# A change to a kernel

A Trainium2 kernel in raw Bass. Each change is traced through the code before it is run; then its result is given, and at the end why.

## The inputs

From the reference program:

~~~python
D_MODEL = 2048
BATCH = 1
SEQ = 512
DEPTH = 1
DEC_BATCH = 8
DEC_SEQ = 8
PAST_LEN = 4096
PAGE_SIZE = 128
CONV_DIM = D_MODEL
CONV_WIDTH = 3
GLA_HEADS = 4
GLA_DK_TOT = D_MODEL // 2
GLA_DV_TOT = D_MODEL
GLA_DK = GLA_DK_TOT // GLA_HEADS
GLA_DV = GLA_DV_TOT // GLA_HEADS
GLA_RANK = 16
GLA_TAU = 16.0
GLA_CHUNK = 64
NORM_EPS = 1e-6
SPLITS = (D_MODEL, D_MODEL, CONV_DIM, CONV_DIM, CONV_DIM, CONV_DIM,
          GLA_DK_TOT, GLA_DK_TOT, GLA_DV_TOT, GLA_DV_TOT, GLA_RANK)
IN_WIDTH = 2 * D_MODEL + 4 * CONV_DIM + 2 * GLA_DK_TOT + 2 * GLA_DV_TOT + GLA_RANK
kernel_name = "hybrid_shortconv_gla_step"
_drawn_inputs = setup_inputs
def setup_inputs(seed: int = 0) -> dict:
    key = jax.random.key(seed)
    ks = jax.random.split(key, 16)
    f32 = jnp.float32
    x_prompt = jax.random.normal(ks[0], (BATCH, SEQ, D_MODEL), f32)
    x_sample = jax.random.normal(ks[1], (DEC_BATCH, DEC_SEQ, D_MODEL), f32)
    state_conv = jax.random.normal(ks[2], (DEPTH, DEC_BATCH, CONV_WIDTH - 1, CONV_DIM), f32)
    state_gla = 0.5 * jax.random.normal(ks[3], (DEPTH, DEC_BATCH, GLA_HEADS, GLA_DK, GLA_DV), f32)
    norm_g = 1.0 + 0.02 * jax.random.normal(ks[4], (DEPTH, D_MODEL), f32)
    w_in = jax.random.normal(ks[5], (DEPTH, D_MODEL, IN_WIDTH), f32) * D_MODEL ** -0.5
    conv_w = jax.random.normal(ks[6], (DEPTH, CONV_WIDTH, CONV_DIM), f32) * CONV_WIDTH ** -0.5
    w_alpha2 = jax.random.normal(ks[7], (DEPTH, GLA_RANK, GLA_DK_TOT), f32) * GLA_RANK ** -0.5
    b_alpha = 0.01 * jax.random.normal(ks[8], (DEPTH, GLA_DK_TOT), f32)
    gla_norm_g = 1.0 + 0.02 * jax.random.normal(ks[9], (DEPTH, GLA_DV), f32)
    w_branch_a = jax.random.normal(ks[10], (DEPTH, CONV_DIM, D_MODEL), f32) * CONV_DIM ** -0.5
    w_branch_b = jax.random.normal(ks[11], (DEPTH, GLA_DV_TOT, D_MODEL), f32) * GLA_DV_TOT ** -0.5
    w_out = jax.random.normal(ks[12], (DEPTH, D_MODEL, D_MODEL), f32) * D_MODEL ** -0.5
    final_norm_g = 1.0 + 0.02 * jax.random.normal(ks[13], (D_MODEL,), f32)
    return {"x_prompt": x_prompt, "x_sample": x_sample, "state_conv": state_conv,
            "state_gla": state_gla, "norm_g": norm_g, "w_in": w_in, "conv_w": conv_w,
            "w_alpha2": w_alpha2, "b_alpha": b_alpha, "gla_norm_g": gla_norm_g,
            "w_branch_a": w_branch_a, "w_branch_b": w_branch_b, "w_out": w_out,
            "final_norm_g": final_norm_g}
def setup_inputs(seed=0):
    import zlib
    import numpy as np
    out = dict(_drawn_inputs(seed))
    spreads = {}
    factors = {'b_alpha': 8.0, 'gla_norm_g': 8.0, 'final_norm_g': 2.773}
    for name, (base, spread) in spreads.items():
        noise = np.random.default_rng([zlib.crc32(name.encode()), seed]).standard_normal(out[name].shape)
        drawn = base * np.exp(spread * noise) if base else spread * noise
        out[name] = __import__('jax').numpy.asarray(drawn.astype(out[name].dtype))
    for name, factor in factors.items():
        out[name] = (out[name] * factor).astype(out[name].dtype)
    return out
~~~

## The kernel

This version passes the check below. Parts that the changes do not touch are left out, as marked.

~~~python
from contextlib import ExitStack
import concourse.bass as bass
from concourse import mybir
ALU = mybir.AluOpType
ACT = mybir.ActivationFunctionType
AX_X = mybir.AxisListType.X
F32 = mybir.dt.float32
F32R = mybir.dt.float32r
U8 = mybir.dt.uint8
P = 128
EPS = 1e-6
TAU = 16.0
LEVELS = [64, 32, 16, 8, 4, 2, 1]
NLEVEL = len(LEVELS) + 1
STEPS = ["k"] * 2 + ["q"] * 2 + ["v"] * 4
NSTEP = len(STEPS)
NHALF = 2 * NSTEP
GATE_UNITS = 8
AT_LOGITS = 0
AT_MASKS = 3
AT_KD = (7, 8)
AT_KEYS = 10
AT_LEVEL = (8, 9, 10, 11, 12, 13, 14, 15)
# ... lines 24 to 30 stand in the diff
RING = 3
SOURCE = ("a11", "a21", "a11", "a12", "a21", "a12", "a22")
SLOTS = (("y11", 0, 1, "y21", 2, "y22", 3),
         ("y12", "y11", 0, 1, "y21", 2, "y22"),
         (3, "y12", "y11", 0, 1, "y21", 2),
         ("y22", 3, "y12", "y11", 0, 1, "y21"))
AHEAD = ((4, 6), (4, 6))
SPLITS = ({-35: 4, -21: 6, -4: 0, 4: 1, 6: 2, 8: 3, 10: 5},
          {-35: 4, -21: 6, -4: 0, 4: 1, 6: 2, 8: 3, 10: 5})
FIRST = [(kind, m) for m in range(8) for kind in ("c", "x", "b", "g")]
FIRST += [("o", m) for m in range(8)]
FIRST += [("ga", m) for m in range(GATE_UNITS // 2, 8)] + [("gb", m) for m in range(8)]
PAIRS_G, PAIRS_B, PAIRS_O = len(FIRST), 8, 8
U_X = 4 * 8
PAIR_A, PAIR_B, PAIR_C = PAIRS_G, PAIRS_G + PAIRS_B, PAIRS_G + 2 * PAIRS_B
NPAIR = PAIR_C + PAIRS_O
A_PAIRS = (1, 2, 3, 4, 5, 6, 7, 0)
MADE = 3
WAY = {2: 3, 1: 4, 5: 5, 3: 6, 6: 7}
SPLIT_WAY = (4, 2)
C_HI = ((2, 0, 3, 7), (4, 1, 0, 7), (5, 0, 7, 8), (6, 1, 7, 8), (6, 2, 7, 8), (8, 3, 0, 8), (8, 4, 7, 8), (10, 5, 0, 8),
        (11, 6, 0, 8))
C_LO = ((2, 0, 3, 7), (4, 1, 0, 7), (5, 0, 7, 8), (6, 1, 7, 8), (7, 2, 7, 8), (8, 3, 0, 8), (9, 4, 7, 8), (10, 5, 0, 8),
        (11, 6, 0, 8))
PLACES, AWAY = 3, 5
SLOTS_S = 4
NG = NPAIR * NPROD
LAST_ORDER = (0, 1, 2, 4, 5, 3, 6)
def hybrid_kernel(nc, x_prompt, x_sample, state_conv, state_gla, norm_g, w_in, conv_w, w_alpha2,
                  b_alpha, gla_norm_g, w_branch_a, w_branch_b, w_out, final_norm_g,
                  const_f32,
                  y_prompt, y_sample, new_conv_prompt, new_gla_prompt, new_conv_sample, new_gla_sample):
    D = x_prompt.shape[2]
    TP = x_prompt.shape[1]
    NS, LS = x_sample.shape[0], x_sample.shape[1]
    TS = NS * LS
    T = TP + TS
    H, DK, DV = state_gla.shape[2:]
    RANK = w_alpha2.shape[1]
    KT = D // P
    NT = TP // P
    KK, VV = DK // P, DV // P
    CH = KT // H
    UNIT = KT * P
    LR_LO = 32
    G_S = TP // 2
    KH = KT // 2
    SCALED_BY_DVE, SCALED_BY_ACT = (3, 0, 1), (4, 2)
    HALF = T // 2
    LAST = T - P
# ... lines 81 to 85 left out
    c_k = c_q + H * DK
    c_v = c_k + H * DK
    c_gg = c_v + H * DV
    c_lr = c_gg + H * DV
# ... lines 90 to 106 left out
    with ctx:
# ... lines 108 to 262 left out
        v_turned, v_saved = sem("v_turned"), sem("v_saved")
        v2_hi, v2_ready = sem("v2_hi"), sem("v2_ready")
        q_set = sem("q_set")
        key_hi, kd_hi, seq_kd, seq_mm, seq_upd = sem("key_hi"), sem("kd_hi"), sem("seq_kd"), sem("seq_mm"), sem("seq_upd")
        st_in = [sem(f"st_in{n}") for n in range(SLOTS_S // 2)]
        st_out = [sem(f"st_out{n}") for n in range(SLOTS_S)]
        inter_saved, chunk_mm, chunk_sq, chunk_state, sp_out = (
            sem(n) for n in ("inter_saved", "chunk_mm", "chunk_sq", "chunk_state", "sp_out"))
        ssq_ready, mean_mm, reps_set, o_ready = sem("ssq_ready"), sem("mean_mm"), sem("reps_set"), sem("o_ready")
        o_out, extra_out = [sem(f"o_out{n}") for n in range(2)], sem("extra_out")
        z_ready, z_out, o_in, c_in = sem("z_ready"), sem("z_out"), [sem(f"o_in{n}") for n in range(2)], sem("c_in")
        tail_ready, tail_turned, tail_saved, tail_out = (
            sem(n) for n in ("tail_ready", "tail_turned", "tail_saved", "tail_out"))
        piece_in = {"a11": [sem(f"a11_in{n}") for n in range(2)], "a22": [sem(f"a22_in{n}") for n in range(2)],
                    "a21": [sem("a21_in")] * 2, "a12": [sem("a12_in")] * 2}
        PER_BUF = {"a11": 2, "a22": 2, "a21": 1, "a12": 1}
        w_sum, part_hi, part_lo, prod_done = (sem(n) for n in ("w_sum", "part_hi", "part_lo", "prod_done"))
        x_raw, x_hi, x_lo = sem("x_raw"), sem("x_hi"), sem("x_lo")
        blk_in = [sem(f"blk_in{p}") for p in range(NPROD)]
        ahead_in, ahead_out = sem("ahead_in"), sem("ahead_out")
        part_saved, c11_read, c12_read, c22_read, c21_act, c21_dve = (
            sem(n) for n in ("part_saved", "c11_read", "c12_read", "c22_read", "c21_act", "c21_dve"))
        conv_done, added, sig_set, sig_read = (sem(n) for n in ("conv_done", "added", "sig_set", "sig_read"))
        gate_out = [sem(f"gate_out{n}") for n in range(2)]
        gate_in = [sem(f"gate_in{n}") for n in range(2)]
        mixed = [sem(f"mixed{n}") for n in range(2)]
        ma_out = [sem(f"ma_out{n}") for n in range(2)]
        ma_in = [sem(f"ma_in{n}") for n in range(2)]
        c_made, t_hi, t_lo, first_sum = (
            sem(n) for n in ("c_made", "t_hi", "t_lo", "first_sum"))
        way_out, t3_out, t2_out = sem("way_out"), sem("t3_out"), sem("t2_out")
        x_row_in = [sem(f"x_row_in{n}") for n in range(PLACES)]
        out_turned, out_sum, squared, weighted, mean_sq, rms_out = (
            sem(n) for n in ("out_turned", "out_sum", "squared", "weighted", "mean_sq", "rms_out"))
        away_out, back_in = sem("away_out"), sem("back_in")
        y_rstd, y_dve, y_act, y_out_sp, y_out = (
            sem(n) for n in ("y_rstd", "y_dve", "y_act", "y_out_sp", "y_out"))
        START = 1
        block = ctx.enter_context(nc.Block())
        U_BODY = 1
        U_O = U_BODY + H * NSTEP + GATE_UNITS
        NH = 2 * (U_O - 1)
        NCH = NT + 1
        EARLY, LATE = range(NT - 1, NT + 1), range(0, NT - 1)
        def head_at(h, stage):
            i, rest = (h - stage) // NHALF, (h - stage) % NHALF
            return i if rest == 0 and 0 <= i < H else None
        def bit_at(h, table):
            for n, stage in enumerate(table):
                i = head_at(h, stage)
                if i is not None:
                    return i, n
            return None, 0
        def state_of(j):
            n = j % SLOTS_S
            return states[:, n, :, :] if n < SLOTS_S - 1 else state_3[:, :, :]
        def wait_turn(eng, s, value):
            eng.wait_ge(s, value)
            eng.sem_inc(passed, 1)
        def load_unit(sp, u, src, par):
            if u >= 2:
                wait_turn(sp, lo_ready, u - 1 + START)
            k, c = src.shape[1], src.shape[2]
            sp.dma_start(raw[par][:, :].rearrange("p (k c) -> p k c", k=k), src).then_inc(raw_in[par], 16)
        def round_hi(act, u, par, turns):
            act.wait_ge(raw_in[par], 16 * turns)
            if u == 2:
                act.wait_ge(code_done, 1)
            elif u > 2:
                act.wait_ge(half_done, 2 * (u - 2))
            nc.scalar.activation(w_hi[par][:, :], raw[par][:, :], ACT.Copy).then_inc(hi_ready, 1)
        def subtract_lo(dve, u, par):
            dve.wait_ge(hi_ready, u + 1)
            nc.vector.tensor_tensor(w_lo[par][:, :], raw[par][:, :], w_hi[par][:, :].bitcast(F32),
                                    ALU.subtract).then_inc(lo_ready, 1)
        PASSES = ((0, 0), (0, 1), (1, 0))
        def y_of(k, b, j):
            return act_y[:, k, b, j * HALF:(j + 1) * HALF]
        def slot_of(slot, b, f32=False):
            if isinstance(slot, int):
                return (x_f32 if f32 else act_x)[:, slot, 1 - b, :, :]
            kh, j = int(slot[1]) - 1, int(slot[2]) - 1
            return (y_f32 if f32 else act_y)[:, kh * KH:(kh + 1) * KH, b, j * HALF:(j + 1) * HALF]
        def aheads(f):
            return sum(len(AHEAD[n]) for n in range(f + 1))
        def split_count(f, p):
            return 4 + NPROD * f + list(SPLITS[f].values()).index(p) + 1
        def phase_of(u):
            return (u >= PAIR_A) + (u >= PAIR_B) + (u >= PAIR_C)
        def psum_of(u):
            if u % 2 == 0:
                return [bank[:, n, 0:HALF] for n in range(3)]
            return [bank[:, 3, 0:HALF], acc[0][:, 0:HALF], acc[0][:, 512:512 + HALF]]
        def tiles_of(u):
            if u >= PAIR_A:
                m = A_PAIRS[u - PAIR_A] if u < PAIR_B else (u - PAIR_B) % PAIRS_B
                return 2 * m, 2 * m + 1
            kind, m = FIRST[u]
            return (2 * m, 2 * m + 1) if kind in ("ga", "gb") else (m, m + KH)
        def c12_done(u):
            if u >= PAIR_C:
                return c12_read, u + 1 - 2 * PAIRS_B
            return (c12_read, u + 1) if u < PAIR_A else (mixed[0], u + 1 - PAIR_A)
        def kind_of(u):
            return FIRST[u][0] if u < PAIR_A else "branch" if u < PAIR_C else "out"
        by_act = [kind_of(u) in ("c", "ga", "gb", "out") for u in range(NPAIR)]
# ... lines 369 to 424 left out
        def _(sp):
# ... lines 426 to 435 left out
            def unit_src(u):
                i, s = divmod(u - U_BODY, NSTEP)
                if i == H:
# ... lines 439 to 515 left out
        def _(pool):
# ... lines 517 to 521 left out
                           gla_norm_g[0].rearrange("(k p) -> k p", p=P)).then_inc(const_in, 16)
            pool.dma_start(conv_rows[:, :], state_conv[0].rearrange("s r d -> (s r) d")).then_inc(const_in, 16)
            for g in range(2):
                w = TS // 2
                for r in range(0, P, w):
                    pool.dma_start(seq_sel[r:r + w, g * (NS // 2):(g + 1) * (NS // 2)],
                                   const_f32[S0 + g * w:S0 + (g + 1) * w,
                                             P + T + g * (NS // 2):P + T + (g + 1) * (NS // 2)]).then_inc(const_in, 16)
            pool.dma_start(mask_stage, const_f32[:, P + T + NS:P + T + NS + NLEVEL * P]).then_inc(const_in, 16)
            pool.wait_ge(const_in, 16 * 13)
            pool.wait_ge(xt_done, NXT)
            def load_w2(i):
                for r0 in LR_ROWS:
                    pool.dma_start(w2_rows[r0:r0 + RANK, :], w_alpha2[0, :, i * DK:(i + 1) * DK]).then_inc(w2_in, 16)
            nc.gpsimd.memset(w2_rows[:, :], 0.0).then_inc(zeroed, 1)
            pool.wait_ge(zeroed, 2)
            pool.dma_start(reset[:, :], const_f32[:, P:P + T]).then_inc(reset_in, 16)
            load_w2(0)
            pool.wait_ge(cst_ready, 1)
            pool.dma_start(c_d[:, 0:KT * 2 * NS], conv_state[:, :, :].rearrange("p k r -> p (k r)")).then_inc(c_out, 16)
            pool.dma_start(c_d[:, KT * 2 * NS:], cvec[:, :]).then_inc(c_out, 16)
            def load_state(i, j):
                rows = state_gla[0, j, i, :, :].rearrange("(k p) v -> k p v", p=P)
                if NS * i + j >= SLOTS_S:
                    pool.wait_ge(st_out[j % SLOTS_S], KK * 16 * (NS // SLOTS_S * i + j // SLOTS_S))
                for kk in range(KK):
                    pool.dma_start(state_of(j)[:, kk, :], rows[kk]).then_inc(st_in[j // 2 % 2], 16)
            for j in range(SLOTS_S - 1):
                load_state(0, j)
            pool.wait_ge(c_out, 32)
            load_state(0, SLOTS_S - 1)
            for h in range(NH):
                i = head_at(h, 2)
                if i is not None and i + 1 < H:
                    pool.wait_ge(logits, i + 1)
                    load_w2(i + 1)
                i = head_at(h, 12)
                if i:
                    for j in range(SLOTS_S):
                        load_state(i, j)
                i, j = bit_at(h - 2, AT_SEQ)
                if i is not None:
                    rows = new_gla_sample[0, j, i, :, :].rearrange("(k p) v -> k p v", p=P)
                    for kk in range(KK):
                        pool.wait_ge(seq_upd, (i * NS + j) * KK + kk + 1)
                        pool.dma_start(rows[kk], state_of(j)[:, kk, :]).then_inc(st_out[j % SLOTS_S], 16)
                    if j + SLOTS_S < NS:
                        load_state(i, j + SLOTS_S)
                i = head_at(h, AT_CHUNK[NT - 1] + 2)
                if i is not None:
                    pool.wait_ge(chunk_state, (i + 1) * NT)
                    pool.dma_start(new_gla_prompt[0, 0, i, :, :].rearrange("(k p) v -> p k v", p=P),
                                   s_prompt[:, :, :]).then_inc(sp_out, 16)
                i, c = bit_at(h - 2, AT_MEAN)
                if i is not None:
                    w = P if c < NT else TS
                    pool.wait_ge(o_ready, i * NCH + c + 1)
                    pool.dma_start(o_d[i * VV:(i + 1) * VV, :, c * P:c * P + w].rearrange("v p t -> p v t"),
                                   o_c[:, c % 2, :, 0:w]).then_inc(o_out[c % 2], 16)
                t = (h - NHALF * H) // 2 - 1
                if h % 2 == 0 and t >= 0:
                    pool.wait_ge(half_saved, h)
                    pool.dma_start(gate_d[0, t], mix_tile[:, 1, :]).then_inc(extra_out, 16)
            pool.wait_ge(half_saved, NH)
            pool.dma_start(gate_d[0, GATE_UNITS - 1], mix_tile[:, 1, :]).then_inc(extra_out, 16)
            for n in range(SLOTS_S):
                pool.wait_ge(st_out[n], KK * 16 * (NS // SLOTS_S) * H)
            pool.wait_ge(sp_out, 16 * H)
            pool.wait_ge(o_out[0], 16 * 3 * H)
            pool.wait_ge(o_out[1], 16 * 2 * H)
            pool.wait_ge(extra_out, 16 * GATE_UNITS)
            def store_z(n):
                u = [v for v in range(NPAIR) if closing[v]][n]
                kind, k = FIRST[u]
                f = 1 if kind == "o" else 0
                pool.wait_ge(z_ready, n + 1)
                pool.dma_start(zt_d[f, 0:4, :, k, :].rearrange("q p t -> p q t"),
                               z_tile(u)[:, :, :].rearrange("p a (j t) -> p (a j) t", j=2)).then_inc(z_out, 16)
                pool.dma_start(zt_d[f, 4:6, :, k, :].rearrange("q p t -> p q t"), sum_12).then_inc(z_out, 16)
                pool.dma_start(zt_d[f, 6, :, k, :], sum_4).then_inc(z_out, 16)
            def load_o(m):
                pool.dma_start(mix[(m + 1) % 2][:, :, :], o_d.rearrange("(a m) p t -> m p a t", a=2)[m]
                               ).then_inc(o_in[m % 2], 16)
            def store_gates(u):
                kind, m = FIRST[u]
                pool.wait_ge(c21_act, sum(by_act[:u + 1]))
                pool.dma_start(gate_d[int(kind == "gb"), 2 * m:2 * m + 2].rearrange("k p t -> p k t"),
                               mix[u % 2][:, :, :]).then_inc(gate_out[u % 2], 16)
            def store_tails(r):
                pool.wait_ge(tail_saved, r + 1)
                for b in range(4):
                    c = (r * 4 + b % 2 * 2 + b // 2 * KH) * P
                    rows = tail_rows[b]
                    pool.dma_start(new_conv_prompt[0, 0, :, c:c + 2 * P], rows[0:2, :]).then_inc(tail_out, 16)
                    pool.dma_start(new_conv_sample[0, :, :, c:c + 2 * P].rearrange("s r d -> (s r) d"),
                                   rows[2:2 + 2 * NS, :]).then_inc(tail_out, 16)
            def load_gate(f, t):
                pool.dma_start(gate_tile[:, t % 2, :], gate_d[f, t]).then_inc(gate_in[t % 2], 16)
            def load_ahead(f, n):
                slot = SLOTS[f + 1][0]
                pool.wait_ge(ahead_out, 32 * (aheads(f - 1) + n))
                pool.dma_start(slot_of(slot, 1, True),
                               zt_d[f, STORED.index(PRODUCTS[AHEAD[f][n]].split()[1])]).then_inc(ahead_in, 16)
            def store_ahead(f, n):
                slot = SLOTS[f + 1][0]
                pool.wait_ge(x_lo, split_count(f, AHEAD[f][n]))
# ... lines 628 to 781 left out
        def _(act):
# ... lines 783 to 829 left out
            def save_half(v):
# ... lines 831 to 834 left out
                if i == H:
                    if j == 0:
                        if n:
                            act.wait_ge(extra_out, 16 * n)
                        else:
                            act.wait_ge(v_turned, VV * H)
# ... lines 841 to 896 left out
                act.wait_ge(v_saved, i * VV + VV)
                if i:
                    act.wait_ge(chunk_mm, i * NCH)
                for g in range(2):
                    own, under, _, _ = row_blocks(g)
                    A(v2[own, g, :], v_rows[own, NT, :], ACT.Copy)
                    ins = A(v2[under, g, :], v_rows[own, NT, :], ACT.Copy)
                ins.then_inc(v2_hi, 1)
            def mask_keys(i, j):
                if i + j:
                    act.wait_ge(seq_mm, i * NS + j)
                if i and j == 0:
                    act.wait_ge(mean_mm, i * NCH)
                act.wait_ge(seq_kd, i + 1)
                A(kd_one[:, :], kd_seq[:, j // (NS // 2), :].bitcast(F32), ACT.Copy, scale=seq_sel[:, j:j + 1]
                  ).then_inc(kd_hi, 1)
            def level_exp(i, l):
                act.wait_ge(lvl_diff, i * len(LEVELS) + l + 1)
                B = LEVELS[l]
                for half, sign in ((0, -1), (1, 1)):
                    ap = dec[:, :, half * MID:(half + 1) * MID]
                    ins = A(ap, ap, ACT.Exp, scale=sign / TAU)
                    if 2 * B <= LS:
                        ap = sample_blocks(dec, 2 * B)[:, :, :, half * B:(half + 1) * B]
                        ins = A(ap, ap, ACT.Exp, scale=sign / TAU)
                ins.then_inc(lvl_exp, 1)
            def abs_logits(i):
                act.wait_ge(logits, i + 1)
                for kk in range(KK):
                    b = cvec[:, i * KK + cbal + kk:i * KK + cbal + kk + 1]
                    A(dec[:, kk, 0:TP], (b_smp, b_out)[kk], ACT.Abs, bias=b)
                    ins = A(dec[:, kk, TP:T], b_gram[:, kk * TS:(kk + 1) * TS], ACT.Abs, bias=b)
                ins.then_inc(abs_done, 1)
            def softplus(i):
                act.wait_ge(abs_done, i + 1)
                A(dec[:, :, :], dec[:, :, :], ACT.Exp, scale=-1.0).then_inc(act_self, 1)
                act.wait_ge(act_self, i + 1)
                A(dec[:, :, :], dec[:, :, :], ACT.Ln, bias=1.0).then_inc(soft_part, 1)
            def decays(i):
                act.wait_ge(cum_ready, i + 1)
                if i:
                    act.wait_ge(seq_upd, i * NS * KK)
                    act.wait_ge(chunk_mm, (i - 1) * NCH + NT)
                A(decay_end[:, :, 0:PAIRED], prompt_blocks(cum, P)[:, :, 0:PAIRED, P - 1], ACT.Exp, scale=1 / TAU)
                A(decay_end[:, :, PAIRED:NT], prompt_blocks(cum, P)[:, :, PAIRED:NT, 0], ACT.Exp, scale=1 / TAU)
                A(decay_end[:, :, NT:NB], sample_blocks(cum, LS)[:, :, :, LS - 1], ACT.Exp, scale=1 / TAU)
                A(qe[:, :, :], cum[:, :, :], ACT.Exp, scale=1 / TAU).then_inc(eb_ready, 1)
            for h in range(NH):
                if h:
                    save_half(h - 1)
                i = head_at(h, AT_LOGITS + 1)
                if i is not None:
                    abs_logits(i)
                i, c = bit_at(h - 1, AT_MEAN)
                if i is not None:
                    root(h, i, c)
                i, c = bit_at(h - 1, AT_CHUNK[:NT])
                if i is not None:
                    chunk_outputs(i, c)
                i = head_at(h - 1, AT_SEQ[-1])
                if i is not None:
                    act.wait_ge(seq_mm, i * NS + NS)
                    A(q_state[:, :], b_smp, ACT.Copy).then_inc(inter_saved, 1)
                i, n = bit_at(h - 1, AT_KD)
                if i is not None:
                    save_kd(i, n)
                i = head_at(h, AT_KEYS)
                if i is not None:
                    save_keys(i)
                i, m = bit_at(h - 1, AT_V)
                if i is not None:
                    save_v(i, m)
                    if m == VV - 1:
                        seq_values(i)
                i, j = bit_at(h, AT_SEQ)
                if i is not None:
                    mask_keys(i, j)
                i, l = bit_at(h, AT_LEVEL[:-1])
                if i is not None:
                    level_exp(i, l)
                i = head_at(h, AT_LOGITS + 1)
                if i is not None:
                    softplus(i)
                i = head_at(h, AT_KD[0] - 1)
                if i is not None:
                    act.wait_ge(kd_diff, i + 1)
                    A(mix_tile[:, :, :], mix_tile[:, :, :], ACT.Exp, scale=-1 / TAU).then_inc(kd_exp, 1)
                i = head_at(h, AT_V[0])
                if i is not None:
                    decays(i)
                if h % 2 == 0 and h + 2 < NH:
                    u = h // 2 + 2
                    round_hi(act, u, u % 2, u // 2 + 1)
                if h == NH - 2:
                    split_hi(0)
                if h - NH in (-6, -5, -2, -1):
                    q = {-6: 0, -5: 1, -2: 2, -1: 3}[h - NH]
                    act.wait_ge(x_raw, q + 1)
                    A(act_x[:, q, 1, :, :], x_f32[:, q, 0, :, :], ACT.Copy).then_inc(x_hi, 1)
            act.wait_ge(half_done, NH)
            split_hi(1)
            save_half(NH - 1)
            def save(u, b, dst, p):
                act.wait_ge(prod_done, end_of(u, p))
                A(dst[:, :], psum_of(u)[b], ACT.Copy).then_inc(part_saved, 1)
            def gate(u, n, j, c):
                dst = mix[u % 2][:, n, j * HALF:(j + 1) * HALF]
# ... lines 1004 to 1057 left out
            for u in range(NPAIR):
                kind = kind_of(u)
                last = kind_of(u - 1) if u else "branch"
                for p in range(NPROD):
                    g = u * NPROD + p
                    if p == 1:
                        if u:
                            act.wait_ge(c11_read, u)
                        else:
                            act.wait_ge(o_ready, NCH * H)
# ... lines 1068 to 1149 left out
        def _(pe):
# ... lines 1151 to 1263 left out
            def pair_queries(i, a):
                pe.wait_ge(q_set, i * (NS // 2) + a + 1)
                if a == 0 and i:
                    pe.wait_ge(inter_saved, i)
                if a == 0 and i + 1 < H:
                    pe.wait_ge(neg_part, i + 2)
                    pe.wait_ge(abs_done, i + 2)
                pe.wait_ge(st_in[a % 2], 2 * KK * 16 * (NS // SLOTS_S * i + a // 2 + 1))
                for b in range(2):
                    for kk in range(KK):
                        r = (b * KK + kk) * (TS // 2)
                        nc.tensor.matmul(b_smp[r:r + TS // 2, :], q_pad[:, a % 2, kk, b, :], state_of(2 * a + b)[:, kk, :],
                                         start=(a == 0), stop=(a == NS // 2 - 1))
            def sample(i, j):
                pe.wait_ge(kd_hi, i * NS + j + 1)
                if j:
                    pe.wait_ge(seq_upd, (i * NS + j) * KK)
                else:
                    pe.wait_ge(v2_ready, i + 1)
                    pe.wait_ge(v_saved, VV * (i + 1))
                for kk in range(KK):
                    mm = nc.tensor.matmul(bank[:, kk, :], kd_one[:, kk * P:(kk + 1) * P],
                                          v2[:, j // (NS // 2), :], start=True, stop=True)
                mm.then_inc(seq_mm, 1)
            def chunk(i, c):
                if c == 0:
                    pe.wait_ge(lvl_merged, i * NLEVEL + NLEVEL)
                    pe.wait_ge(v_saved, VV * (i + 1))
                    pe.wait_ge(kd_saved, 2 * i + 2)
                    pe.wait_ge(seq_kd, i + 1)
                    pe.wait_ge(qe_ready, i + 1)
                    if i + 1 < H:
                        pe.wait_ge(neg_part, i + 2)
                        pe.wait_ge(abs_done, i + 2)
                else:
                    pe.wait_ge(chunk_sq, i * NT + c)
                    pe.wait_ge(chunk_state, i * NT + c)
                b = block_of(c)
                for v in range(VV):
                    out = b_out[:, v * P:(v + 1) * P]
                    nc.tensor.matmul(out, v_rows[:, b, v * P:(v + 1) * P], scores[:, b * P:(b + 1) * P],
                                     start=True, stop=(c == 0))
                    for kk in range(KK if c else 0):
                        nc.tensor.matmul(out, s_prompt[:, kk, v * P:(v + 1) * P],
                                         qe[:, kk, b * P:(b + 1) * P], start=False, stop=(kk == KK - 1))
                for kk in range(KK):
                    mm = nc.tensor.matmul(b_chunk[kk], kd_rows[:, b, kk * P:(kk + 1) * P],
                                          v_rows[:, b, :], start=True, stop=True)
                mm.then_inc(chunk_mm, 1)
            def sample_outputs(i):
                pe.wait_ge(chunk_sq, i * NT + NT)
                pe.wait_ge(inter_saved, i + 1)
                if i + 1 < H:
                    pe.wait_ge(kd_saved, 2 * i + 4)
                for v in range(VV):
                    out = b_out[:, v * TS:(v + 1) * TS]
                    nc.tensor.matmul(out, q_state[:, v * P:(v + 1) * P], pair[:, :], start=True, stop=False)
                    mm = nc.tensor.matmul(out, v_rows[:, NT, v * P:(v + 1) * P], scores[:, TP:T],
                                          start=False, stop=True)
                mm.then_inc(chunk_mm, 1)
            def mean(h, i, c):
                w = P if c < NT else TS
                pe.wait_ge(ssq_ready, i * NCH + c + 1)
                pe.wait_ge(half_saved, h + 1)
                nc.tensor.matmul(half_bank[h % 2][:, HALF:HALF + w], mean_w[:, :], ssq[:, 0:w], start=True, stop=True
                                 ).then_inc(mean_mm, 1)
            for h in range(NH):
                u, j = U_BODY + h // 2, h % 2
                par = u % 2
                if h >= 2:
                    pe.wait_ge(half_saved, h - 1)
                else:
                    pe.wait_ge(h_lo, (NT - 1) * (KT // G4) + 3 if h == 0 else NXT)
                i, c = bit_at(h - 2, AT_MEAN)
                if i is not None:
                    pe.wait_ge(o_ready, i * NCH + c + 1)
                if h == 0:
                    pe.wait_ge(hi_ready, u + 1)
                elif j == 0:
                    pe.wait_ge(lo_ready, u + 1 + START)
                i = head_at(h - 1, AT_CHUNK[NT])
                order = [(k, n) for k in range(KT) for n in range(len(PASSES))]
                if h == 0:
                    order = sorted(order, key=lambda kn: PASSES[kn[1]][0])
                for k, n in order:
                    a, b = PASSES[n]
                    if i is not None and (k, n) == (1, 0):
                        sample_outputs(i)
                    if h == 0 and (k, n) == (CODE_AT, 0):
                        pe.wait_ge(h_lo, NXT)
                        forget_code(NT - 1).then_inc(code_done, 1)
                    if h == 0 and (k, a) == (0, 1):
                        pe.wait_ge(lo_ready, u + 1 + START)
                    mm = nc.tensor.matmul(half_bank[h % 2][:, 0:HALF], (w_hi, w_lo)[a][par][:, k * P:(k + 1) * P],
                                          y_of(k, b, j), start=(k == 0 and n == 0), stop=(k == KT - 1 and n == 2))
                mm.then_inc(half_done, 1)
                i = head_at(h, AT_LOGITS)
                if i is not None:
                    logits_of(i)
                if h == AT_MASKS:
                    pe.wait_ge(neg_part, 1)
                    pe.wait_ge(abs_done, 1)
                    for l in range(len(LEVELS)):
                        tr = nc.tensor.transpose(acc[0][:, l * P:(l + 1) * P], mask_stage[:, l * P:(l + 1) * P],
                                                 ident[:, :])
                    tr.then_inc(cst_t, 1)
# ... lines 1370 to 1389 stand in the diff
            pe.wait_ge(o_ready, NCH * H)
            pe.wait_ge(seq_upd, NS * H * KK)
            def turn_tails(r):
                pe.wait_ge(tail_ready, r * 4 + 4)
                if r:
                    pe.wait_ge(tail_saved, r)
                else:
                    pe.wait_ge(half_saved, NH)
                for q in range(KH):
                    t = r * 4 + q % 4 + q // 4 * KH
                    tr = nc.tensor.transpose(acc[1][0:2 * NS + 2, q * P:(q + 1) * P],
                                             tail_c[:, t * (2 * NS + 2):(t + 1) * (2 * NS + 2)], ident[:, :])
                tr.then_inc(tail_turned, 1)
            def turned(u, n, c, out):
                t0 = c * P if c < NT else LAST
                return nc.tensor.transpose(out, mix[u % 2][:, n, t0:t0 + P], ident[:, :])
            def turn_out(u, n):
                m = u - PAIR_C
                if n == 0:
                    pe.wait_ge(c11_read, u + 1)
                    pe.wait_ge(*c12_done(u))
                else:
                    pe.wait_ge(c22_read, u + 1)
                    pe.wait_ge(*c21_done(u))
                if 2 * m + n:
                    pe.wait_ge(out_sum, 2 * m + n)
                for c in range(NT + 1):
                    tr = turned(u, n, c, acc[1][:, c * P:(c + 1) * P])
                tr.then_inc(out_turned, 1)
            def turn_early():
                pe.wait_ge(c22_read, NPAIR)
                pe.wait_ge(*c12_done(NPAIR - 1))
                pe.wait_ge(out_sum, 2 * (PAIRS_O - 1))
                for n in range(2):
                    for c in EARLY:
                        o = (2 * EARLY.index(c) + n) * P
                        tr = turned(NPAIR - 1, n, c, acc[1][:, o:o + P])
                tr.then_inc(out_turned, 1)
            def turn_first_late():
                pe.wait_ge(c11_read, NPAIR)
                for c in LATE:
                    tr = turned(NPAIR - 1, 0, c, acc[1][:, (4 + c) * P:(5 + c) * P])
                tr.then_inc(out_turned, 1)
            def turn_late():
                pe.wait_ge(c11_read, NPAIR - 1)
                pe.wait_ge(*c21_done(NPAIR - 1))
                for c in LATE:
                    tr = turned(NPAIR - 1, 1, c, bank[:, 0, c * P:(c + 1) * P])
                tr.then_inc(out_turned, 1)
# ... lines 1439 to 1496 left out
        def _(dve):
# ... lines 1498 to 1771 left out
                dve.wait_ge(v_turned, VV * i)
                if i:
                    dve.wait_ge(ssq_ready, (i - 1) * NCH + NT)
                for t0, t1, w, last in ((0, MID, P, P - 1), (MID, TP, P, 0), (TP, T, LS, LS - 1)):
                    for kk in range(KK):
                        c, to = (t[:, kk, t0:t1].rearrange("p (c n) -> p c n", n=w) for t in (cum, mix_tile))
                        ins = V.tensor_tensor(to, c, c[:, :, last:last + 1].to_broadcast(list(c.shape)), ALU.subtract)
                ins.then_inc(kd_diff, 1)
            def decay_keys(i):
                dve.wait_ge(kd_exp, i + 1)
                dve.wait_ge(half_saved, NHALF * i + 4)
                for kk in range(KK):
                    both = [t.rearrange("p (g o t) -> p g o t", g=2, o=1).to_broadcast([P, 2, 4, TS // 2])
                            for t in (mix_tile[:, kk, TP:T], qk[:, 1, kk, TP:T])]
                    V.tensor_tensor(dec[:, kk, 0:2 * P].rearrange("p (g o t) -> p g o t", g=2, o=4), *both, ALU.mult)
                V.tensor_tensor(mix_tile[:, :, 0:TP], mix_tile[:, :, 0:TP], qk[:, 1, :, 0:TP], ALU.mult
                                ).then_inc(kd_ready, 1)
            def all_masks():
                dve.wait_ge(cst_t, 2)
                staged, n = mask_stage[:, :].rearrange("p (l t) -> p l t", t=P), len(LEVELS)
                link(V.tensor_tensor(masks[:, 0:n, :], staged[:, 0:n, :],
                                     acc[0][:, 0:n * P].rearrange("p (l t) -> p l t", t=P), ALU.add))
                link(V.tensor_copy(masks[:, n, :], staged[:, n, :]))
            for h in range(NH):
                if h == AT_MASKS + 1:
                    all_masks()
                i, l = bit_at(h, AT_LEVEL[:-1])
                if i is not None:
                    level_diff(i, l)
                i = head_at(h, AT_LOGITS + 1)
                if i is not None:
                    neg_logits(i)
                ij = bit_at(h - 1, AT_SEQ)
                if ij[0] is not None:
                    sample_update(*ij)
                ic = bit_at(h - 1, AT_CHUNK[:NT])
                if ic[0] is not None:
                    chunk_update(*ic)
                i = head_at(h, AT_KEYS)
                if i is not None:
                    key_parts(i)
                i = head_at(h, AT_KD[0] - 1)
                if i is not None:
                    key_diff(i)
                il = bit_at(h - 1, AT_LEVEL)
                if il[0] is not None:
                    level_merge(*il)
                i = head_at(h - 1, AT_V[-1])
                if i is not None:
                    seq_values(i)
                i, j = bit_at(h, AT_SEQ)
                if i is not None and j % 2 == 0:
                    pad_queries(i, j // 2)
                ic = bit_at(h - 1, AT_MEAN)
                if ic[0] is not None:
                    normalise(h, *ic)
                i, l = bit_at(h, AT_LEVEL[:-1])
                if i is not None:
                    level_mult(i, l)
                i = head_at(h, AT_LOGITS + 1)
                if i is not None:
                    log_decays(i)
                i = head_at(h, AT_KD[0] - 1)
                if i is not None:
                    decay_keys(i)
                i = head_at(h, AT_V[0])
                if i is not None and i + 1 < H:
                    split_w2(i + 1)
                if i is not None:
                    dve.wait_ge(eb_ready, i + 1)
                    V.tensor_tensor(qe[:, :, :], qe[:, :, :], qk[:, 0, :, :], ALU.mult).then_inc(qe_ready, 1)
                ic = bit_at(h - 1, AT_CHUNK)
                if ic[0] is not None:
                    sum_squares(*ic)
                late = h - h % 2
                if h % 2 == (late % NHALF == AT_KD[0] - 1) and late + 2 < NH:
                    subtract_lo(dve, late // 2 + 2, late // 2 % 2)
                if h - NH in (-9, -8, -7):
                    h_diff(0, (0, 0), (0, 1), h - NH + 9)
                if h == NH - 6:
                    dve.wait_ge(seq_mm, NS * H)
                    dve.wait_ge(sp_out, 16 * H)
                    h_neg(1, 0, (1, 1), 0)
                    h_neg(1, 0, (1, 1), 1)
                if h == NH - 5:
                    dve.wait_ge(x_hi, 1)
                    x_low(0)
                if h == NH - 4:
                    for r in range(SLOTS_S):
                        dve.wait_ge(st_out[r], KK * 16 * (NS // SLOTS_S) * H)
                    dve.wait_ge(o_ready, NCH * H)
                    h_diff(2, (1, 1), (0, 1), 0)
                    h_diff(2, (1, 1), (0, 1), 1)
                if h == NH - 3:
                    h_diff(2, (1, 1), (0, 1), 2)
                    dve.wait_ge(o_out[0], 16 * 3 * H)
                    dve.wait_ge(o_out[1], 16 * 2 * H)
                    h_neg(3, 1, (1, 0), 0)
                if h == NH - 2:
                    split_lo(0)
                    add_pieces(1)
                    add_pieces(2)
                    dve.wait_ge(x_hi, 2)
                    x_low(1)
                    h_neg(3, 1, (1, 0), 1)
                if h == NH - 1:
                    dve.wait_ge(x_hi, 3)
# ... lines 1879 to 2284 left out
~~~

## The check

Each version is built for the chip and then run in the instruction-level simulator with its race detector on. The run must end, and the outputs must be finite and agree with the reference within bounds. A version can fail by a data race, a semaphore race, a deadlock, NaN or inf, wrong values, a read of memory that it has not written, or a refusal by the build. The simulator fills memory that was never written with NaN and refuses most reads of bytes that still belong to an earlier tile.

## Change 1, to the kernel above

~~~diff
--- before.py
+++ after.py
@@ -24,7 +24,7 @@
 AT_V = (10, 12, 14, 16)
 AT_SEQ = (18, 19, 20, 21, 22, 23, 24, 25)
 AT_CHUNK = (17, 18, 19, 20, 26)
-AT_MEAN = (18, 19, 20, 21, 27)
+AT_MEAN = (18, 19, 20, 22, 28)
 PRODUCTS = ("a11 b11", "s1 t1", "s2 t2", "a12 b21", "s3 t3", "s4 b22", "a22 t4")
 NPROD = len(PRODUCTS)
 STORED = ("b11", "t3", "b21", "b22", "t1", "t2", "t4")
@@ -1370,20 +1370,23 @@
                 i, c = bit_at(h, AT_CHUNK[:NT])
                 if i is not None:
                     chunk(i, c)
-                i, j = bit_at(h, AT_SEQ)
-                if i is not None:
-                    if j % 2 == 0:
-                        pair_queries(i, j // 2)
-                    sample(i, j)
+                seq, j = bit_at(h, AT_SEQ)
+                if seq is not None and j % 2 == 0:
+                    pair_queries(seq, j // 2)
+                i, c = bit_at(h, AT_MEAN[:NT])
+                if i is not None:
+                    mean(h, i, c)
+                if seq is not None:
+                    sample(seq, j)
                 i, n = bit_at(h, AT_KD)
                 if i is not None:
                     turn_kd(i, n)
                 i, m = bit_at(h, AT_V)
                 if i is not None:
                     turn_v(i, m)
-                i, c = bit_at(h, AT_MEAN)
-                if i is not None:
-                    mean(h, i, c)
+                i = head_at(h, AT_MEAN[NT])
+                if i is not None:
+                    mean(h, i, NT)
                 i, l = bit_at(h, AT_LEVEL)
                 if i is not None:
                     level(i, l)
~~~

### Trace

1. The diff, hunk by hunk.
- Hunk 1: `AT_MEAN` goes from (18,19,20,21,27) to (18,19,20,22,28). Chunk c=3 and c=4 (NT=4) move one half later. Its users are PE `mean` at h, the PE `o_ready` wait at h-2, ACT `root` and DVE `normalise` at h-1, and the pool `o_d` store at h-2.
- Hunk 2: on PE, `mean` for c<4 now sits between `pair_queries` and `sample`. `mean` for c=4 stays after `turn_v`. It touches `ssq_ready`, `half_saved`, `mean_mm`, `half_bank[h%2][:, HALF:HALF+w]` and `ssq`.
- Constants: NHALF=16, H=4, NCH=5, NH=2·(32+8)=80, HALF=288.

2. Does the moved `mean` wait on something that needs PE's later `sample`? `mean(h,i,c)` has `pe.wait_ge(ssq_ready, i * NCH + c + 1)` and `pe.wait_ge(half_saved, h + 1)`. `half_saved` = h+1 comes from `save_half(h)`, the first call in ACT's trip h+1. ACT must therefore finish its whole trip h. Head 0, h=18, c=0, ACT trip 18 in order:
- `save_half(17)`.
- `chunk_outputs(0,0)`, needing chunk 0, issued at PE h=17.
- `mask_keys(0,0)`, which skips the `seq_mm` and `mean_mm` waits and needs `seq_kd` ≥1.
- `round_hi` for u=11, needing `half_done` ≥18.

For h=19, `mask_keys(0,1)` waits `seq_mm` ≥1, given by `sample(0,0)` at PE h=18. For h=22, `mask_keys(0,4)` waits `seq_mm` ≥4, given at h=21. No printed ACT wait in trip h names `sample` of trip h.

3. ACT trip 22 also runs `AT_KD[0]-1` for head 1 (22-16=6): `act.wait_ge(kd_diff, 2)`. DVE `key_diff(1)` in trip 22 follows `sample_update(0,3)`, whose sample was issued at PE h=21. Its printed tail waits `v_turned` ≥ 4, done at h=16, and `dve.wait_ge(ssq_ready, (i - 1) * NCH + NT)` = 4. That count comes from `sum_squares(0,3)` in DVE trip 21 (h-1=20). It is met before trip 22 begins on DVE. The head of `key_diff` is left out.

4. The `ssq_ready` wait. `sum_squares(i,c)` is late in DVE trip `AT_CHUNK[c]+1`: 18, 19, 20, 21, 27. For c=0, DVE trip 18 has `pad_queries(0,0)` and `level_mult` before it; `AT_LEVEL[:-1]` is 8..14 and 24..30, so no level work lies in trip 18. In trip 19, `sample_update(0,0)` needs PE h=18, `chunk_update(0,1)` needs chunk 1 at h=18, and `normalise(0,0)` needs `root` in ACT trip 19, which needs `mean` at h=18. All are from earlier PE trips, so `ssq_ready` ≥2 is reachable at h=19. For c=3 the count is ready a trip early, and for c=4 at h=28 it comes from DVE trip 27. No cycle appears here.

5. The `ssq` buffer has one slot: `ssq[:, 0:w]`. Is it overwritten before the later `mean` reads it? `sum_squares(3)` writes in DVE trip 21, `mean(3)` reads at PE h=22, and `sum_squares(4)` writes in DVE trip 27. Between them DVE runs `normalise(0,3)` in trip 23, which consumes the result of `mean(3)` through `root`. `sum_squares(i+1,0)` is in trip 34, after `normalise(i,4)` in trip 29. The bodies of `root`, `normalise` and `sum_squares` are left out. The order of calls writer, mean, normalise, next writer is unchanged on DVE.

6. The PSUM bank. `mean` writes `half_bank[h % 2]` columns 288 onward after `save_half(h)` has read it. `root(h,…)` and `normalise(h,…)` receive h, as they did for stages of both parities (18, 19). The next main matmul into that bank is at h+2, guarded by `bit_at(h - 2, AT_MEAN)` and `pe.wait_ge(o_ready, i * NCH + c + 1)`, which moves with the table. For c=3 this is h=24 waiting `o_ready` ≥4 from DVE trip 23. For c=4 it is h=30 waiting ≥5 from DVE trip 29.

7. Can DVE reach `normalise` in those trips?
- Trip 23: `sample_update(0,4)` needs PE h=22; `root` in ACT trip 23 directly follows `save_half(22)`.
- Trip 29: `level_diff` l=5 of head 1 and `level_merge` for h-1=28 precede it. They depend on PE level work of h≤28 and on DVE's earlier trips.
- ACT trip 28, needed by `mean(4)` at h=28: `level_exp(1,4)` waits `lvl_diff` from DVE trip 28, which precedes PE's `level(1,4)`. The same shape held at h=27 with l=3. ACT trip 28 has `save_v` for h-1=27, which is not a stage, so none runs.
- `turn_v(1,1)` at h=28 is issued before `mean`, and its `save_v` is in ACT trip 29 after `root`.

No wait points forward in PE's stream.

8. The buffer that `normalise(c=3)` reads. `chunk_outputs(0,3)` in ACT trip 21 saves chunk 3's output, and `normalise(0,3)` now reads it in DVE trip 23 instead of 22. `key_diff(1)` and `decay_keys(1)` in trip 22 write `mix_tile` and `dec`, and now come before `normalise(0,3)`. In trip 22 of the passing code the order was `key_diff`, then `normalise(0,3)`, then `decay_keys`. So `mix_tile` did not hold that data, since `key_diff` already overwrote it first; its wait on `ssq_ready` ≥4 covers the squares only. `decay_keys` writes `dec[:, kk, 0:2 * P]`, and this is newly ahead of `normalise(0,3)`. `dec` held softplus of head 1 from ACT trip 17 onward, read by `log_decays` in trip 17, so it could be scratch in 18..22. Whether `root` or `normalise` use it is decided in lines left out. The likely destination of `normalise` is `o_c[:, c % 2]`, which the printed pool store reads behind `o_ready`.

9. For c=4, `sample_outputs(i)` writes `b_out` during h=27, and `normalise(0,4)` moves to DVE trip 29. The next printed writer of `b_out` is `logits_of(2)` at h=32, after the `o_ready` ≥5 wait at h=30; `turn_kd(1,·)` at h=23, 24 lies before. `turn_v(1,1)` at h=28 and `level` at 28 now precede `normalise(0,4)`; their destinations are left out. `turn_v(1,0)` at h=26 and `level` at 27 already surrounded it.

10. `act.wait_ge(mean_mm, i * NCH)` in `mask_keys(i,0)` at h=34 holds the write of `kd_one` until `mean(0,4)` at 28 is done, and is still met. `mean(0,0)` now precedes `sample(0,0)`, while `mask_keys(0,0)` runs in ACT trip 18, before `save_half(18)`. That order already held in the passing code, so `kd_one` and the c<4 `ssq` were live together.

11. Pool: stores move to h=24 and 30, each behind `o_ready`. The state store at pool h=24 (j=4) needs only `seq_upd` from DVE trip 23. Last head: `mean` at 70 and 76, `normalise` at 77. DVE at h == NH-4 = 76 has `dve.wait_ge(o_ready, NCH * H)` = 20.

12. The 20th increment of `o_ready` comes from `normalise(3,4)`. DVE calls it when `bit_at(h - 1, AT_MEAN)` matches: h-1 = 28+48 = 76, so h=77. In the passing code it was h-1=75, h=76, issued earlier in the same trip than the wait. Now the wait for 20 sits in trip 76 and the incrementing instruction is behind it in trip 77 of the same strict FIFO queue. The count stands at 19. PE's guard at h+2 treats `o_ready` as the end of `normalise`, the last stage of the chain, though the incrementing line is left out. Were ACT's `root` the source, it would also be in trip 77, behind `mean` at 76, and reachable; the store of `o_c` on `o_ready` points to `normalise`.

13. Weighing. Steps 8 and 9 leave only unproven aliasing. Step 12 is certain on every schedule: DVE blocks at h=76 on its own later increment, and PE at h=78 and the pool stall after it. The forecast is a deadlock.

Verdict before the run: it deadlocks (chance of passing: 5 in 100).

### Result

The version deadlocked.

~~~text
DeadlockException: Deadlock detected!
simulate(): machine quiescent with 8 timeline(s) still parked — deadlock:
  Core 0: DVE waits for an instruction of its own.
  Core 0: DVE is stuck at I-26999 (TensorTensor, kernel.py:1617): o_ready (Sem178) is 19 and must be >= 20. DVE I-27017 (TensorTensor, kernel.py:1753) would add 1, but comes 11 instructions after this wait, on the same engine.
  Core 0: PL is stuck at I-1259 (DMACopy, kernel.py:579): o_ready (Sem178) is 19 and must be >= 20. DVE I-27017 (TensorTensor, kernel.py:1753) would add 1, but comes 11 instructions after I-26999, where DVE is stuck.
  Core 0: ACT is stuck at I-2722 (Activation, kernel.py:995): x_raw (Sem201) is 2 and must be >= 3. DVE I-27020 (EventSemaphore, just before kernel.py:1626) would add 1, but comes 13 instructions after I-26999, where DVE is stuck; 1 more instruction would add to it.
  Core 0: SP is stuck at I-268 (DMACopy, kernel.py:453): part_lo (Sem199) is 0 and must be >= 5. DVE I-27026 (TensorTensor, kernel.py:1590) would add 1, but comes 17 instructions after I-26999, where DVE is stuck; 531 more instructions would add to it.
  Core 0: PE is stuck at I-10797 (EventSemaphore, just before kernel.py:1357): o_ready (Sem178) is 19 and must be >= 20. DVE I-27017 (TensorTensor, kernel.py:1753) would add 1, but comes 11 instructions after I-26999, where DVE is stuck.
~~~

## Trying a fix

Step 12 found this: DVE is stuck at I-26999 with `o_ready` at 19 of 20, and its own I-27017 is 11 instructions later. The slot work guarded by `NCH * H` must follow `normalise(3, 4)` into trip 77, keeping stage 28.

~~~diff
--- before.py
+++ after.py
@@ -1860,5 +1860,5 @@
                     dve.wait_ge(x_hi, 1)
                     x_low(0)
-                if h == NH - 4:
+                if h == NH - 3:
                     for r in range(SLOTS_S):
                         dve.wait_ge(st_out[r], KK * 16 * (NS // SLOTS_S) * H)
~~~

In trip 77 `normalise(3, 4)` precedes the wait for 20, and the three `h_diff(2, ...)` parts keep their order. ACT needs `x_raw` 3 only in trip 78. The `o_out[0]` wait of 192 needs the pool's trip 78 store, which waits on `o_ready`, not on later DVE work. Remaining risk is a race the deadlock hid: left-out buffers of `root` or `normalise` may alias data written behind the wait where DVE was stuck. A pass is likelier than not. Chance of passing: 79 in 100.

The patched version passed the check.

The run confirms the cause and shows that no race hid behind the deadlock in the simulator; the patched version was not run on a chip. The patch cures the fault and keeps the whole change. It gives up running the first two `h_diff(2, ...)` parts in trip 76, with the `st_out` waits moved along. "must follow" is too strong: an earlier last `normalise` would also do. That `h_diff` raises `x_raw` rests on a left-out body.

## Why change 1 failed

The rule is that a wait must not stand ahead of an increment that it counts on the same in-order queue. The Trainium skill, "PSUM — Partial Sum Buffer", states that the VectorE queue is strict FIFO. Before the change, stage 27 put the last `normalise` in trip 76, ahead of the block with the wait. A chip would hang too (not run), since an in-order queue cannot reach the increment.

The trace in hindsight. The forecast was right, and by the real cause. Steps 11 and 12 decided it, and both hold. Step 12 rested on the left-out line that increments `o_ready`; the message settles it as an instruction of DVE. Steps 3, 5, 8 and 9 rested on left-out bodies (`key_diff`'s head, `root`, `normalise`, `sum_squares`, destinations of `turn_v`, `level` and `logits_of`, whose write to `b_out` step 9 calls printed though it is only inferred from the read in `abs_logits`). The patched version keeps stages 22 and 28 for every head, so the orderings doubted in steps 8 and 9 stand in it and drew no report from the simulator; on a chip they are not run.

To carry over. When a stage constant in a hand-scheduled loop moves later, compute the trip of its last increment for the last head, and compare it with every tail block at a fixed trip (such as `h == NH - 4`) that waits for the full count, above all on the engine that does the incrementing.
